# A change to a kernel

A Trainium2 kernel in Tile. Each change is traced through the code before it is run; then its result is given, and at the end why.

## The inputs

From the reference program:

~~~python
D_MODEL = 1024
BATCH = 1
SEQ = 512
DEPTH = 2
GRID_W = 64
CTX_LEN = 256
N_EVEN = (DEPTH + 1) // 2
N_ODD = DEPTH // 2
HEAD_DIM_A = 64
E_A = D_MODEL
HEADS_A = E_A // HEAD_DIM_A
E_B = D_MODEL
LORA_W = 64
LORA_A = 64
SHORT_CONV = 3
E_C = 2 * D_MODEL
CONF_CONV = 31
PROJ_EVEN = 4 * E_A + 4 * E_B
EVEN_SPLITS = [E_A, 2 * E_A, 3 * E_A, 4 * E_A, 4 * E_A + E_B, 4 * E_A + 2 * E_B, 4 * E_A + 3 * E_B]
RMS_EPS = 1e-6
LN_EPS = 1e-5
GN_EPS = 64e-5
kernel_name = "hybrid_rwkv7_shortconv_conformer_dit"
_drawn_inputs = setup_inputs
def setup_inputs(seed: int = 0) -> dict:
    key = jax.random.key(seed)
    ks = iter(jax.random.split(key, 40))
    nrm = lambda shape, s: jax.random.normal(next(ks), shape, jnp.float32) * s
    uni = lambda shape, lo, hi: jax.random.uniform(next(ks), shape, jnp.float32, lo, hi)
    D = D_MODEL
    return {
        "x": nrm((BATCH, SEQ, D), 1.0),
        "c": nrm((BATCH, D), 1.0),
        "ctx": nrm((BATCH, CTX_LEN, D), 1.0),
        "c_ctx": nrm((D,), 1.0),
        "mod_w": nrm((DEPTH, D, 3 * D), 0.5 * D ** -0.5),
        "mod_b": nrm((DEPTH, 3 * D), 0.01),
        "g_pre": 1.0 + nrm((DEPTH, D), 0.02),
        "g_post": 1.0 + nrm((DEPTH, D), 0.02),
        "ev_w_in": nrm((N_EVEN, D, PROJ_EVEN), D ** -0.5),
        "ev_w_out": nrm((N_EVEN, E_A + E_B, D), (E_A + E_B) ** -0.5),
        "ev_mu_rkv": uni((N_EVEN, 3, E_A), 0.0, 1.0),
        "ev_mu_wa": uni((N_EVEN, 2, D), 0.0, 1.0),
        "ev_w0": uni((N_EVEN, 2, E_A), -6.0, -0.5),
        "ev_w1": nrm((N_EVEN, 2, D, LORA_W), D ** -0.5),
        "ev_w2": nrm((N_EVEN, 2, LORA_W, E_A), 0.5 * LORA_W ** -0.5),
        "ev_a0": nrm((N_EVEN, 2, E_A), 0.1),
        "ev_a1": nrm((N_EVEN, 2, D, LORA_A), D ** -0.5),
        "ev_a2": nrm((N_EVEN, 2, LORA_A, E_A), 0.5 * LORA_A ** -0.5),
        "ev_k_k": 0.85 + nrm((N_EVEN, E_A), 0.05),
        "ev_k_a": 1.0 + nrm((N_EVEN, E_A), 0.05),
        "ev_r_k": nrm((N_EVEN, 2, HEADS_A, HEAD_DIM_A), 0.1),
        "ev_lnx_w": 1.0 + nrm((N_EVEN, E_A), 0.02),
        "ev_lnx_b": nrm((N_EVEN, E_A), 0.01),
        "ev_sc_w": nrm((N_EVEN, SHORT_CONV, E_B), SHORT_CONV ** -0.5),
        "od_w_in": nrm((N_ODD, D, 3 * E_C), D ** -0.5),
        "od_dw_w": nrm((N_ODD, CONF_CONV, E_C), CONF_CONV ** -0.5),
        "od_dw_b": nrm((N_ODD, E_C), 0.01),
        "od_ln_w": 1.0 + nrm((N_ODD, E_C), 0.02),
        "od_ln_b": nrm((N_ODD, E_C), 0.01),
        "od_w_out": nrm((N_ODD, E_C, D), E_C ** -0.5),
    }
def setup_inputs(seed=0):
    import zlib
    import numpy as np
    out = dict(_drawn_inputs(seed))
    spreads = {}
    factors = {'mod_b': 3.266,
     'g_pre': 3.867,
     'g_post': 6.965,
     'ev_mu_wa': 3.896,
     'ev_w1': 6.425,
     'ev_w2': 6.448,
     'ev_a0': 7.632,
     'ev_k_k': 22.088,
     'ev_k_a': 2.817,
     'ev_lnx_w': 200.0,
     'ev_lnx_b': 200.0,
     'od_dw_b': 8.0,
     'od_ln_w': 133.541,
     'od_ln_b': 200.0,
     'ctx': 3.237,
     'c_ctx': 7.036}
    for name, (base, spread) in spreads.items():
        noise = np.random.default_rng([zlib.crc32(name.encode()), seed]).standard_normal(out[name].shape)
        drawn = base * np.exp(spread * noise) if base else spread * noise
        out[name] = __import__('jax').numpy.asarray(drawn.astype(out[name].dtype))
    for name, factor in factors.items():
        out[name] = (out[name] * factor).astype(out[name].dtype)
    return out
~~~

## The kernel

This version passes the check below. Parts that the changes do not touch are left out, as marked.

~~~python
import math
from contextlib import ExitStack, nullcontext
import concourse.bass as bass
import concourse.tile as tile
from concourse import mybir
from concourse._compat import with_exitstack
F32 = mybir.dt.float32
F32R = mybir.dt.float32r
AF = mybir.ActivationFunctionType
ALU = mybir.AluOpType
PSUM = bass.MemoryType.PSUM
DRAM = bass.MemoryType.DRAM
P = 128
D = 1024
KT = 8
SEQ = 512
CTX = 256
TOK = CTX + SEQ
NPAIR = 8
CH = 64
NCTX = CTX // CH
NLAT = SEQ // CH
NCH = NCTX + NLAT
EC = 2048
NDFT = 79
NPROD = 119
LIGHT_AFTER = ((0, None, 0), (None, 1, 4))
HEAVY_AFTER = ((3, None, 3, 2), (5, None, None, None))
CONV_AFTER = (0, 2, 7, 6)
PA_ORDER = ((0, 1), (1, 0), (1, 1), (0, 0))
HEAVY = ("ANB", "ANBV")
STAGE = ("KLSMHVvF", "OPLSMHF", "OSPLMHFC")
FILL_R = (0, 0, 2, 3, 4, 4, 4, 4)
FILL_Z = (0, 1, 1, 1, 3, 3, 3, 3)
ZR = (slice(0, 64), slice(64, 128))
KAPPA = math.exp(-0.5)
RMS_EPS = 1e-6
LN_EPS = 1e-5
GN_EPS = 64e-5
COLS = ([("c", 8), ("c_ctx", 8)],
# ... lines 41 to 45 left out
def kernel_body(ctx: ExitStack, tc: tile.TileContext, I: dict, out: bass.AP):
    nc = tc.nc
    V, S, G, T = nc.vector, nc.scalar, nc.gpsimd, nc.tensor
    def mm(o, lhsT, rhs, start, stop):
        env["pe"] = T.matmul(o, lhsT, rhs, start=start, stop=stop)
        return env["pe"]
    def mm3(o, ah, al, bh, bl, start, stop, go=mm):
        go(o, ah, bh, start, False)
        go(o, ah, bl, False, False)
        go(o, al, bh, False, stop)
    cp = ctx.enter_context(tc.tile_pool(name="cp", bufs=1))
    dp = ctx.enter_context(tc.tile_pool(name="dp", bufs=1, space=DRAM))
    def const(name, shape, dt=F32):
        return cp.tile(shape, dt, tag=name, name=name)
    ident = const("ident", [P, P])
# ... lines 61 to 77 left out
    for gi, grp in enumerate(COLS):
        colt.append(const(f"cols{gi}", [P, sum(n for _, n in grp)]))
        off = 0
        for nm, n in grp:
            colpos[nm] = (gi, off, n)
            off += n
    def col(nm, j, n=1):
        gi, off, _ = colpos[nm]
        return colt[gi][:, off + j : off + j + n]
    s2 = const("s2", [P, KT, 2])
    modc0 = const("modc0", [P, 16, 2])
    gsc0 = const("gsc0", [P, 8, 2])
# ... lines 90 to 93 left out
    ysp = dp.tile([16, P, SEQ], F32, tag="ysp", name="ysp")
    psp = dp.tile([NPAIR, 4, P, SEQ], F32, tag="psp", name="psp")
    x1d = dp.tile([4, P, D], F32, tag="x1d", name="x1d")
    h0d = dp.tile([NPAIR, P, P], F32, tag="h0d", name="h0d")
    dwd = dp.tile([NPROD, EC], F32, tag="dwd", name="dwd")
    gvd = dp.tile([2, D], F32, tag="gvd", name="gvd")
    ps = ctx.enter_context(tc.tile_pool(name="ps", bufs=1, space=PSUM))
    w_in = I["ev_w_in"][0]
    wo = I["ev_w_out"][0]
    ORDER = list(range(8, 16)) + list(range(8))
    env = {"lo": V, "first": False}
    def bank(name, tag):
        return ps.tile([P, 512], F32, tag=tag, name=name, bufs=2 if tag in ("at", "zo") else 1)
    def hilo(src, raw, hi, lo, eng=nc.sync):
        if eng:
            eng.dma_start(raw if len(src.shape) == 2 else raw.rearrange("p (k c) -> p k c", c=src.shape[2]), src)
        else:
            raw = src
        S.copy(hi, raw)
        env["lo"].tensor_tensor(out=lo, in0=raw, in1=hi, op=ALU.subtract)
        return hi, lo
    def outproj(m0, tags, ks, held, early=lambda k: (None, None, None), between={}):
        acc = [[bank(f"o{m0 + m}{n}", tags[2 * m + n]) for n in range(2)] for m in range(2)]
        for k in ks:
            y, yr, ws = early(k)
            if y is None:
                y = op.tile([P, 512], F32R, tag="y", name=f"y{m0}_{k}", bufs=4)
# ... lines 121 to 123 left out
            else:
                if yr is None:
                    yr = op.tile([P, 256], F32, tag="yr", name=f"yr{m0}_{k}", bufs=4)
                hilo(ysp[k, :, m0 * P : m0 * P + 2 * P], yr, yh, yl)
            if k not in held:
                if ws is None:
                    ws = [op.tile([P, D], F32, tag="wr", name=f"wr{m0}_{k}", bufs=3)] + [
                        op.tile([P, D], F32R, tag="w", name=f"w{x}{m0}_{k}", bufs=6) for x in "hl"]
                held[k] = hilo(wo[k * P : (k + 1) * P, :], *ws)
            wh, wl = held[k]
            for m in range(2):
                ms = slice(m * P, (m + 1) * P)
                for n in range(2):
                    ns = slice(n * 512, n * 512 + 512)
                    mm3(acc[m][n], yh[:, ms], yl[:, ms], wh[:, ns], wl[:, ns], k == ks[0], k == ks[-1])
            if k in between:
                between[k]()
        return acc
    l0, rs = ExitStack(), ExitStack()
    flip = {"mm": 0, "at": 0}
    I32 = mybir.dt.int32
    RMAGIC = float(0x5F3759DF - (1 << 22) - (1 << 31))
    def ps_mm(name):
        flip["mm"] ^= 1
        return ps.tile([P, 512], F32, tag=f"mm{flip['mm']}", name=name)
    def ps_at(name):
        return ps.tile([P, 512], F32, tag="at", name=name, bufs=2)
    cvp = l0.enter_context(tc.tile_pool(name="cvp", bufs=1, reuse_waits="tile"))
    hlp = rs.enter_context(tc.tile_pool(name="hlp", bufs=1, reuse_waits="tile", side="right"))
    wp = rs.enter_context(tc.tile_pool(name="wp", bufs=2, reuse_waits="tile", side="right"))
    wk = l0.enter_context(tc.tile_pool(name="wk", bufs=1, reuse_waits="tile"))
    NBUF = {"tmp": 3, "bon": 3, "AR": 6, "BK": 2, "BKt": 4, "UV": 2, "E": 2, "PC0": 4, "PC1": 4, "rnq": 2,
            "H": 2}
    SIZE = {"AR": D, "BK": 1536, "BKt": D, "UV": 2 * D, "O": 768, "X": D, "E": 4 * D, "P": 528, "H": 256, "HP": 256,
            "h0": 256, "PC0": 8, "PC1": 8, "rnq": 48, "xtmp": 144}
    def w(tag, name, dt=F32):
        return wk.tile([P, SIZE.get(tag, 512)], dt, tag=tag, name=name, bufs=NBUF.get(tag, 1))
    def ch3(t, x=CH):
        return t.rearrange("p (c x) -> p c x", x=x)
    def small(name, shape):
        return cvp.tile(shape, F32, tag=name, name=name)
# ... lines 165 to 174 left out
    mwB = [cvp.tile([P, SEQ], F32, tag=f"{t}{z}", name=f"mwb{t}{z}") for t in ("tanhl", "xal") for z in range(2)]
    lorl = []
    hlat = tuple(hlp.tile([P, KT, SEQ], F32R, tag=t, name=t) for t in ("hlh", "hll"))
    hlp.tile([P, 8], F32, tag="pad", name="padh")
    E0 = w("E", "hctx", F32R).rearrange("p (a k c) -> p a k c", a=2, k=KT)
    hch, hcl = E0[:, 0], E0[:, 1]
    E1 = w("E", "ectx")
    G.memset(sg[:, :, 0:66:65], 0.0)
    uhs = [ps.tile([P, 512], F32, tag=f"uh{i}", name=f"uh{i}") for i in range(2)]
    half = {}
    def hc(nmh, j):
        return hcol[:, half[nmh] + j : half[nmh] + j + 1]
    def start():
        def rows(gi, eng):
            rw = w(("P", "kk", "kd", "a")[gi], f"rows{gi}")
            n_all = 0
            for nm, n in COLS[gi]:
                src = colsrc[nm]
                while len(src.shape) > 1:
                    src = src.rearrange("a b -> (a b)" if len(src.shape) == 2 else "a b c -> (a b c)")
                eng.dma_start(rw[n_all : n_all + n, 0:P], src.rearrange("(a b) -> a b", b=P))
                n_all += n
            return rw, n_all
        def turn(gi, rw, n_all):
            pt = ps_at(f"rowsT{gi}")
            T.transpose(pt[:, :n_all], rw[:n_all, 0:P], ident[:n_all, :n_all])
            V.tensor_copy(colt[gi], pt[:, :n_all])
        turn(0, *rows(0, nc.scalar))
        S.activation(s2[:, :, 0], col("c", 0, 8), AF.Silu)
        S.activation(s2[:, :, 1], col("c_ctx", 0, 8), AF.Silu)
        dft = w("xtmp", "dft")[:31, :NPROD]
        tokt = [w("AR", f"tok{j}") for j in range(6)]
        for j in range(6):
            nc.sync.dma_start(tokt[j], I["ctx"][0, j * P : (j + 1) * P, :] if j < 2 else
                              I["x"][0, (j - 2) * P : (j - 1) * P, :])
        uvt = [w("UV", f"uvt{k}") for k in range(2)]
        mws = [E1[:, D * q : D * q + D] for q in range(4)] + [w("X", "mw4"), uvt[1][:, D : 2 * D]]
        hp = [t[:, 0:D] for t in uvt] + [w(t, f"hp{k}")[:, 0:D] for k, t in enumerate(("BKt",) * 4 + ("BK",) * 2)]
        for j in range(6):
            rs = ss6[:, 8 + j : 9 + j]
            sq_ = S.activation(hp[7], tokt[j], AF.Square, accum_out=ss6[:, j : j + 1])
            S.activation(rs, ss6[:, j : j + 1], AF.Sqrt, bias=epsr[:, 0:1], scale=1.0 / D)
            V.reciprocal(rs, rs)
            V.tensor_scalar(out=tokt[j], in0=tokt[j], scalar1=rs, scalar2=None, op0=ALU.mult)
        nc.gpsimd.dma_start(dft, I["dft"])
        whs = []
        for n in range(4):
            ns = slice(n * 512, n * 512 + 512)
            dww = w("lwh", "dww3") if n == 3 else cvp.tile([P, SEQ], F32, tag=("cg", "yb", "gz")[n], name=f"dww{n}")
            nc.gpsimd.dma_start(dww[:31], I["od_dw_w"][0, :, ns])
            pw = ps_mm(f"pwh{n}")
            mm(pw[:NPROD], dft, dww[:31], True, True)
            wh = w(("k_", "v_", "r_", "lwl")[n], f"wh{n}")
            with tc.issue_after(sq_.ins):
                S.copy(wh[:NPROD], pw[:NPROD])
            whs.append((ns, wh))
        rws = [rows(gi, nc.gpsimd) for gi in (1, 2, 3)]
        for ns, wh in whs:
            nc.gpsimd.dma_start(dwd[0 : NPROD - 1, ns], wh[: NPROD - 1])
        nc.gpsimd.dma_start(dwd[NPROD - 1 : NPROD, :], I["od_dw_b"])
        mp = ps.tile([P, 512], F32, tag="zo", name="mp", bufs=2)
        V.memset(mp, 0.0)
        mps = []
        for kt in range(KT):
            mwk = []
            for b in range(2):
                mw = mws[(2 * kt + b) % 6]
                env["last"] = nc.sync.dma_start(mw, I["mod_w"][0, kt * P : (kt + 1) * P, b * D : b * D + D])
                mwk.append(mw)
            go = pinned()
            for q in (2, 3, 0, 1):
                mp_ = go(mp[32 * q : 32 * q + 2, :], s2[:, kt, :], mwk[q // 2][:, q % 2 * 512 : q % 2 * 512 + 512],
                         kt == 0, kt == KT - 1)
            mps.append(mp_.ins)
        with tc.issue_after(env["last"].ins):
            first_w["k0"] = load_w(8, "k0")
            first_w["k1"] = early_w(9, mws[1])
        with tc.issue_after(mps[4]):
            for gi in range(3):
                turn(gi + 1, *rws[gi])
        mrow = E1[:, 0:512]
        V.tensor_copy(mrow[:, 0:256], mp[:, 0:256])
        S.copy(mrow[:, 256:512], mp[:, 256:512])
        mt = ps_at("mt")
        for j in range(4):
            T.transpose(mt[:, j * P : (j + 1) * P], mrow[:, j * P : (j + 1) * P], ident)
        V.tensor_tensor(out=modc0.rearrange("p (q j) b -> p q j b", q=4),
                        in0=mt.rearrange("p (j q x) -> p q j x", j=4, q=4)[:, :, :, 0:2],
                        in1=col("mod_b0", 0, 16).rearrange("p (q j) -> p q j", q=4).unsqueeze(3).to_broadcast([P, 4, 4, 2]),
                        op=ALU.add)
        V.scalar_tensor_tensor(out=gsc0, in0=modc0[:, 8:16, :], scalar=1.0,
                               in1=col("g_pre0", 0, 8).unsqueeze(2).to_broadcast([P, 8, 2]),
                               op0=ALU.add, op1=ALU.mult)
        for kt in range(KT):
            for c0, cn in ((0, 1), (257, 2), (771, 1)):
                G.memset(hp[kt][:, c0 : c0 + cn], 0.0)
        for kt in range(KT):
            for (j0, nj, o0) in ((0, 2, 1), (2, 4, 259)):
                pt = ps_mm(f"xt{kt}_{j0}")
                with tc.issue_after(mps[min(kt + 2, KT - 1)]):
                    for j in range(nj):
                        T.transpose(pt[:, j * P : (j + 1) * P], tokt[j0 + j][:, kt * P : (kt + 1) * P], ident)
                S.copy(hp[kt][:, o0 : o0 + nj * P], pt[:, : nj * P])
        for (z, n, d0) in ((1, CTX, 1), (0, SEQ, 259)):
            for kt in range(KT):
                hv = hp[kt][:, d0 : d0 + n]
                dh_, dl_ = (hch, hcl) if z else hlat
                S.activation(dh_[:, kt, :], hv, AF.Identity, scale=gsc0[:, kt, z : z + 1], bias=modc0[:, kt, z : z + 1])
                if z == 0 and kt % 2:
                    S.activation(hv, hv, AF.Identity, scale=gsc0[:, kt, z : z + 1], bias=modc0[:, kt, z : z + 1])
                else:
                    V.tensor_scalar(out=hv, in0=hv, scalar1=gsc0[:, kt, z : z + 1],
                                    scalar2=modc0[:, kt, z : z + 1], op0=ALU.mult, op1=ALU.add)
                V.tensor_tensor(out=dl_[:, kt, :], in0=hv, in1=dh_[:, kt, :], op=ALU.subtract)
        V.tensor_scalar(out=omu, in0=col("mu_rkv", 0, 24), scalar1=-1.0, scalar2=1.0, op0=ALU.mult, op1=ALU.add)
        V.tensor_scalar(out=hmu, in0=col("mu_rkv", 0, 24), scalar1=0.5, scalar2=None, op0=ALU.mult)
        V.tensor_scalar(out=owa, in0=col("mu_wa", 0, 16), scalar1=-1.0, scalar2=1.0, op0=ALU.mult, op1=ALU.add)
        V.tensor_scalar(out=hwa, in0=col("mu_wa", 0, 16), scalar1=0.5, scalar2=None, op0=ALU.mult)
        V.tensor_scalar(out=hka, in0=col("k_a", 0, 8), scalar1=0.5, scalar2=None, op0=ALU.mult)
        V.tensor_scalar(out=oka, in0=hka, scalar1=-1.0, scalar2=1.0, op0=ALU.mult, op1=ALU.add)
        ho = 0
        for nmh, nh in (("w0", 16), ("a0", 16), ("lnx_w", 8), ("lnx_b", 8), ("sc_w", 24)):
            V.tensor_scalar(out=hcol[:, ho : ho + nh], in0=col(nmh, 0, nh), scalar1=0.5, scalar2=None, op0=ALU.mult)
            half[nmh] = ho
            ho += nh
        return hp
    def start_w1():
        w1 = []
        for x, tags in (("w", ("tmp", "tmp")), ("a", ("tmp", "r_"))):
            w1.append([w(t, f"{x}1{b}").rearrange("p (k z r) -> p k z r", k=4, z=2) for b, t in enumerate(tags)])
            for b in range(2):
                for z in range(2):
                    nc.sync.dma_start(w1[-1][b][:, :, z, :],
                                        I[f"ev_{x}1"][0, z, 512 * b : 512 * b + 512].rearrange("(k p) r -> p k r", p=P))
        nc.sync.dma_start(blk, I["blk"])
        nc.sync.dma_start(ctr, I["ctr"])
        nc.sync.dma_start(maskE, I["maskE"])
        nc.sync.dma_start(scm, I["scm"])
        return w1
    def lora(hp, w1, between):
        pwl, pal = (ps.tile([P, 512], F32, tag="zo", name=n, bufs=2) for n in ("pwl", "pal"))
        pwc = ps_at("pwc")
        for kt in range(KT):
            h1 = hp[kt][:, 1:771]
            dh = w("AR", f"dh{kt}")[:, 0:770]
            V.tensor_tensor(out=dh, in0=hp[kt][:, 0:770], in1=hp[kt][:, 2:772], op=ALU.add)
            for (zi, pl) in ((0, pwl), (1, pal)):
                xw = E1[:, (2 * kt + zi) % 4 * D : (2 * kt + zi) % 4 * D + 770]
                S.activation(xw, h1, AF.Copy, scale=owa[:, zi * 8 + kt : zi * 8 + kt + 1])
                V.scalar_tensor_tensor(out=xw, in0=dh, scalar=hwa[:, zi * 8 + kt : zi * 8 + kt + 1], in1=xw,
                                       op0=ALU.mult, op1=ALU.add)
                lhs = w1[zi][kt // 4][:, kt % 4].rearrange("p a b -> p (a b)")
                mm(pl, lhs, xw[:, 258:770], kt == 0, kt == KT - 1)
                mm(pwc[:, zi * CTX : (zi + 1) * CTX], lhs, xw[:, 0:CTX], kt == 0 and zi == 0, kt == KT - 1 and zi == 1)
            if kt % 2:
                between()
        lorl.extend([cvp.tile([P, SEQ], F32R, tag=f"{t}{z}", name=f"{t}{z}") for z in range(2)] for t in ("tanhl", "xal"))
        S.activation(lorc[0], pwc[:, 0:CTX], AF.Tanh)
        S.copy(lorc[1], pwc[:, CTX : 2 * CTX])
        for i, pl in enumerate((pwl, pal)):
            t, th = w("tmp", f"lor{i}"), w("tmp", f"lorh{i}", F32R)
            S.activation(t, pl, AF.Copy if i else AF.Tanh)
            S.copy(th, t)
            for z in range(2):
                rows, hr, lr = (slice(64 * x, 64 * x + 64) for x in (z, i, 1 - i))
                S.copy(lorl[i][z][hr], th[rows])
                V.tensor_tensor(out=lorl[i][z][lr], in0=t[rows], in1=th[rows], op=ALU.subtract)
    def lo_for(nm):
        env["lo"] = V
    def w_half(src, name):
        raw = wp.tile([P, 512], F32, tag="wr", name="wr" + name, bufs=2)
        hi, lo = (wp.tile([P, 512], F32R, tag="w" + x, name=f"w{x}{name}", bufs=3) for x in "hl")
        with tc.high_priority() if env["first"] else nullcontext():
            return hilo(src, raw, hi, lo)
    def early_w(cb, raw):
        res = []
        for b in range(2):
            t = w("AR", f"wk1{b}", F32R)
            src = w_in[512 * b : 512 * b + 512, cb * P : (cb + 1) * P].rearrange("(k p) c -> p k c", p=P)
            res.append(hilo(src, raw[:, 512 * b : 512 * b + 512], t[:, 0:512], t[:, 512:1024]))
        return res
    def load_w(cb, name):
        lo_for(name)
        src = w_in[:, cb * P : (cb + 1) * P].rearrange("(k p) c -> p k c", p=P)
        return [w_half(src[:, 4 * b : 4 * b + 4, :], f"{name}{b}") for b in range(2)]
    def proj(wt, o, h):
        for kt in range(KT):
            ks = slice(kt % 4 * P, kt % 4 * P + P)
            wh, wl = wt[kt // 4]
            mm3(o, wh[:, ks], wl[:, ks], h[0][:, kt, :], h[1][:, kt, :], kt == 0, kt == KT - 1)
    def shifted(pl, res, p, which):
        j, n = which * 8 + p, pl.shape[1]
        S.activation(res, pl, AF.Copy, scale=omu[:, j : j + 1])
        V.scalar_tensor_tensor(out=res[:, 1:n], in0=pl[:, 0 : n - 1], scalar=hmu[:, j : j + 1],
                               in1=res[:, 1:n], op0=ALU.mult, op1=ALU.add)
        V.scalar_tensor_tensor(out=res[:, 0 : n - 1], in0=pl[:, 1:n], scalar=hmu[:, j : j + 1],
                               in1=res[:, 0 : n - 1], op0=ALU.mult, op1=ALU.add)
    def project(p, which, rc=None, between=None):
# ... lines 373 to 384 left out
        rl = cvp.tile([P, SEQ], F32, tag=tag, name="l" + nm)
        shifted(pl, rl, p, which)
        nc.gpsimd.dma_start(psp[p, which], rl)
    def state(lat, x):
        ps_ = [x] if lat else [2 * x, 2 * x + 1]
        m = SEQ // len(ps_)
        return {"lat": lat, "nm": ("l" if lat else "c") + str(x), "p": x,
                "parts": [(p, slice(j * m, (j + 1) * m)) for j, p in enumerate(ps_)]}
    def prep_ctx(b, between=None, st=None, kinds=(1, 2), inner=None):
        st = st or state(False, b)
        for which in kinds:
            st["rkv"[which]] = t = w("rkv"[which] + "_", "rkv"[which] + st["nm"])
            for p, cs in st["parts"]:
                project(p, which, t[:, cs], inner)
                if between:
                    between()
        return st
    def prep_lat(p):
        st = state(True, p)
        st["H"] = w("h0", f"h0_{p}")[:, 0:P].rearrange("p (z x) -> p z x", z=2)
        for which in (1, 2, 0):
            t = w("rkv"[which] + "_", "rkv"[which] + st["nm"])
            nc.gpsimd.dma_start(t, psp[p, which])
            st["rkv"[which]] = t
        nc.gpsimd.dma_start(st["H"], h0d[p].rearrange("p (z x) -> p z x", z=2))
        return st
    def anchored(st, i):
        es = ExitStack()
        if st is not None and i is not None:
            for x in st["anc"][min(i, len(st["anc"]) - 1)]:
                es.enter_context(tc.issue_after(x))
        return es
    def rsqrt(y, hx, u):
        V.tensor_scalar(out=y.bitcast(I32), in0=hx.bitcast(I32), scalar1=-0.5, scalar2=RMAGIC, op0=ALU.mult, op1=ALU.add)
        for _ in range(3):
            V.tensor_tensor(out=u, in0=y, in1=y, op=ALU.mult)
            V.tensor_tensor(out=u, in0=u, in1=hx, op=ALU.mult)
            V.scalar_tensor_tensor(out=y, in0=u, scalar=1.5, in1=y, op0=ALU.subtract, op1=ALU.mult)
    def light(st, an=None):
        la = LIGHT_AFTER[an is not None and an["lat"]]
        with anchored(an, la[0]):
            light0(st)
        for z in range(2):
            with anchored(an, la[z + 1]):
                lightz(st, z)
    def light0(st):
        lat, nm, parts = st["lat"], st["nm"], st["parts"]
        k_, r_ = st["k"], st.get("r")
# ... lines 433 to 449 left out
        def low_(i, z, name):
            pl = ps_at(name)
            if lat:
                mm(pl, lwh[:, i, z, :], lorl[i][z], True, False)
                mm(pl, lwl[:, i, z, :], lorl[i][z], False, True)
            else:
                rows = slice(64 * z, 64 * z + 64)
                for lw, (_, cs) in zip(lws, parts):
                    mm(pl[:, cs], lw[rows, i, :], lorc[i][rows, :], True, True)
            return pl
# ... lines 460 to 466 left out
        rw = w("rnq", "rnq" + nm)
        rq, hx, ru = (rw[:, 16 * i : 16 * i + 16] for i in range(3))
        V.tensor_scalar(out=hx, in0=ct.rearrange("p (a b) -> p a b", b=32)[:, :, 0], scalar1=1e-24, scalar2=0.5,
                        op0=ALU.max, op1=ALU.mult)
# ... lines 471 to 473 left out
        kk = w("kk", "kk" + nm)
# ... lines 475 to 481 left out
    bufs = {}
    def buf(tag, st, z=0):
        key = (tag, st["lat"], st["p"] % 2, z)
        if key not in bufs:
            if tag == "E" and not st["lat"]:
                t = E1[:, st["p"] % 2 * 2 * D : st["p"] % 2 * 2 * D + 2 * D]
            else:
                t = w(tag, "%s%d%d%d" % key)
            bufs[key] = t.rearrange("p (h q x) -> p h q x", h=2, q=16) if tag == "E" else ch3(t, P)
        return bufs[key]
    def lightz(st, z):
        lat, nm, parts, low, kk = (st[x] for x in ("lat", "nm", "parts", "low", "kk"))
        k_, r_, bon = st["k"], st.get("r"), st.get("bon")
# ... lines 495 to 511 left out
        S.activation(cumf, cumf, AF.Exp, scale=-0.5 * KAPPA)
        PC = w(f"PC{z}", f"PC{nm}{z}")
        S.copy(PC, cum[:, :, 64])
        st["PC"].append(PC)
        kd = w("kd", f"kd{nm}{z}")
        for p, cs in parts:
            S.activation(kd[:, cs], a[:, cs], AF.Identity, scale=hka[:, p : p + 1], bias=oka[:, p : p + 1])
        V.tensor_tensor(out=kd, in0=kd, in1=k_, op=ALU.mult)
# ... lines 520 to 527 left out
        V.scalar_tensor_tensor(out=a, in0=a, scalar=1.0, in1=kk, op0=ALU.add, op1=ALU.mult)
        AR = ch3(w("AR", f"AR{nm}{z}"), P)
        BK = ch3(w("BK", f"BK{nm}{z}"), 3 * CH)
# ... lines 531 to 542 left out
        V.scalar_tensor_tensor(out=BK[:, :, ZR[1]], in0=ba, scalar=0.5, in1=iPr, op0=ALU.mult, op1=ALU.mult)
        V.tensor_tensor(out=BK[:, :, ZR[0]], in0=kdc, in1=iPr[:, :, ::-1] if z else iPr, op=ALU.mult)
# ... lines 545 to 547 left out
    def pinned(behind=()):
        prev = []
        def go(o, lhsT, rhs, start=True, stop=True, op=mm):
            e = op(o, lhsT, rhs, start, stop)
            if not prev:
                for x in behind:
                    tc.add_manual_dep(e.ins, x.ins.name,
                                      mybir.DependencyInfo(mybir.DependencyClass.Sync, mybir.DependencyReason.DATA),
                                      reason="both banks free")
            if prev:
                tc.add_manual_dep(e.ins, prev[-1].name,
                                  mybir.DependencyInfo(mybir.DependencyClass.NoSync, mybir.DependencyReason.DATA),
                                  reason="written order")
            prev[:] = [e.ins]
            return e
        return go
    def tr(o, a, idn, start, stop):
        return T.transpose(o, a, idn)
    def kb(BK, h, c):
        return BK[ZR[h], c, h * CH : h * CH + P]
    def heavy(st, an=None):
        ha = (None,) * 4 if an is None else HEAVY_AFTER[an["lat"]]
        lat, nm = st["lat"], st["nm"]
        UV = buf("UV", st)
        E = buf("E", st)
        st["UV"], st["E"], st["BKt"] = UV, E, [buf("BKt", st, z) for z in range(2)]
        def pa():
            for gi, (z, g) in enumerate(PA_ORDER if lat else ((0, 0), (1, 0))):
                with anchored(an, ha[gi if lat else 2 * gi]):
                    AR, BK = st["AR"][z], st["BK"][z]
# ... lines 578 to 589 left out
        def pb():
            for z in range(2):
                pbs = [ch3(ps_at(f"pb{nm}{z}{h}")) for h in range(2)]
                go = pinned(st["ev"] if lat else ())
                st["ev"] = []
                for c in range(NLAT):
                    for h in (1, 0):
                        go(pbs[h][:, c, :], kb(st["BK"][z], h, c), ident[ZR[h], ZR[h]], op=tr)
                for h in range(2):
                    st["ev"].append(S.copy(st["BKt"][z][:, :, ZR[h]], pbs[h]))
        def nt():
            for h in range(2):
                for b in range(2):
                    rs = slice(64 * (1 - h) + 32 * b, 64 * (1 - h) + 32 * b + 32)
                    S.copy(Nt[rs], E[rs, h, :, 32 * b : 32 * b + 32])
        def pv():
            pv, v_ = ch3(ps_at(f"pv{nm}")), st["v"]
            for c in range(NLAT):
                for h in range(2):
                    mm(pv[ZR[h], c, :], v_[ZR[h], c * CH : (c + 1) * CH], ctr[ZR[h], ZR[h]], True, True)
            for z in range(2):
                for h in range(2):
                    src = pv[ZR[h]].rearrange("p (j c) x -> p j c x", j=2)
                    dst = UV[ZR[h], z * NLAT : (z + 1) * NLAT, ZR[h]].rearrange("p (j c) x -> p j c x", j=2)
                    S.copy(dst, src if lat or not z else src[:, :, ::-1, :])
        def po():
            if lat:
                bon = st["bon"]
                pb = ps_at("pbon" + nm)
                mm(pb, blk, bon, True, True)
                V.scalar_tensor_tensor(out=bon, in0=pb, scalar=0.5, in1=st["v"], op0=ALU.mult, op1=ALU.mult)
# ... lines 621 to 623 left out
    def solve(st):
        nm, E = st["nm"], st["E"]
        Xt = w("X", "X" + nm)
        X = Xt.rearrange("p (a b) -> p a b", b=32)
        Yt = w("Y", "Y" + nm)
        Y = Yt.rearrange("p (a b) -> p a b", b=16)
# ... lines 630 to 642 left out
        nm, E, Y = st["nm"], st["E"], st["Y"]
# ... lines 644 to 665 left out
    def chain_ctx(st, i):
        UV, E, BKt, AR, PC = (st[x] for x in ("UV", "E", "BKt", "AR", "PC"))
        nm, b, uh, H = st["nm"], st["p"], uhs[0], st.get("H")
        def four(t):
            return t[:, 0:256].rearrange("p (k x) -> p k x", x=CH)
        Hn = four(w("H", f"H{nm}_{i}"))
        st["H"] = Hn
        zo = ps.tile([P, 512], F32, tag="zo", name=f"zo{nm}_{i}", bufs=2)
# ... lines 674 to 689 left out
        def pc(k, i):
            return PC[k // 2][:, 4 * (1 - k % 2 if k // 2 else k % 2) + i :][:, 0:1]
# ... lines 692 to 705 left out
    def scale_H(st, H, i):
        t = w("HP", f"HP{st['nm']}_{i}")[:, 0:P].rearrange("p (z x) -> p z x", z=2)
        for z in range(2):
            S.activation(t[:, z, :], H[:, z, :], AF.Copy, scale=st["PC"][z][:, i : i + 1])
        return t
    def chain_lat(st, i):
        nm, p = st["nm"], st["p"]
        UV, E, BKt, AR, PC = st["UV"], st["E"], st["BKt"], st["AR"], st["PC"]
# ... lines 714 to 717 left out
        H, HP = st["H"], st["HP"]
        cs = (i, nch - 1 - i)
        O = st["O"]
        zo = ps.tile([P, 4, CH], F32, tag="zo", name=f"zo{nm}_{i}", bufs=2)
# ... lines 722 to 757 left out
    def gate(p, cb, nm):
        wt = load_w(cb + p, f"{nm}{p}")
        pz = ps_mm(f"p{nm}{p}")
        proj(wt, pz, hlat)
        g = cvp.tile([P, SEQ], F32, tag="gz", name=f"g{nm}{p}")
        S.activation(g, pz, AF.Tanh, scale=0.5)
        V.scalar_tensor_tensor(out=g, in0=g, scalar=1.0, in1=pz, op0=ALU.add, op1=ALU.mult)
        return g
    def finish(st):
# ... lines 767 to 769 left out
        rw = wk.tile([P, 32], F32, tag="orq", name=f"orq{p}")
        S.activation(ch3(sq), O3, AF.Square)
        V.tensor_reduce(rw[:, 0:8], ch3(sq), mybir.AxisListType.X, ALU.add)
        V.tensor_scalar(out=rw[:, 0:8], in0=rw[:, 0:8], scalar1=0.5 / CH, scalar2=0.5 * GN_EPS, op0=ALU.mult, op1=ALU.add)
        rsqrt(rw[:, 8:16], rw[:, 0:8], rw[:, 16:24])
        V.tensor_tensor(out=O3, in0=O3, in1=rw[:, 8:16].unsqueeze(2).to_broadcast([P, 8, CH]), op=ALU.mult)
        po = ps.tile([P, 512], F32, tag="zo", name=f"po{p}", bufs=2)
        go = pinned()
# ... lines 778 to 783 left out
        V.scalar_tensor_tensor(out=oT, in0=po, scalar=hc("lnx_w", p), in1=oT, op0=ALU.mult, op1=ALU.add)
        V.scalar_tensor_tensor(out=oT, in0=oT, scalar=hc("lnx_b", p), in1=gz, op0=ALU.add, op1=ALU.mult)
        nc.gpsimd.dma_start(ysp[p], oT)
    def fill(p):
        project(p, 0)
        gz = gate(p, 24, "za")
        nc.gpsimd.dma_start(psp[p, 3], gz)
    def after(anchor):
        return tc.issue_after(anchor) if anchor is not None else nullcontext()
    def conv_branch(p, an=None):
# ... lines 794 to 798 left out
        cg = cvp.tile([P, SEQ], F32, tag="cg", name=f"cg{p}")
# ... lines 800 to 804 left out
        V.tensor_tensor(out=cx[:, :, 1:65], in0=ch3(pxb), in1=ch3(cg), op=ALU.mult)
        yb = cvp.tile([P, SEQ], F32, tag="yb", name=f"yb{p}")
# ... lines 807 to 814 left out
        V.tensor_tensor(out=yb, in0=pbg, in1=yb, op=ALU.mult)
        with after(anchors[3]):
            gz = gate(p, 56, "zb")
        V.tensor_tensor(out=yb, in0=yb, in1=gz, op=ALU.mult)
        nc.gpsimd.dma_start(ysp[8 + p], yb)
    first_w = {}
    hp = start()
# ... lines 822 to 824 left out
    lorc = [lorc_[:, 0:CTX], lorc_[:, CTX : 2 * CTX]]
    mws = [w(t, f"mwr{i}")[:, 0:512] for i, t in enumerate(("O", "lwh", "bon", "bon"))]
    mv = {"n": 0}
    def home(g, q):
        if g % 2:
            return mws[q]
        return mwB[q] if g < 8 else E1[:, 2 * D + 512 * q : 2 * D + 512 * q + 512]
    def rest():
        n = mv["n"]
        mv["n"] += 1
        if n:
            g = n - 1
            half_, kt = g // 8, g % 8
            if kt == 0:
                mv["acc"] = uhs[0] if half_ == 0 else ps.tile([P, 512], F32, tag="zo", name="mpb", bufs=2)
                V.memset(mv["acc"], 0.0)
            go = pinned()
            qs = (3, 2, 1, 0) if g % 2 else (0, 1, 2, 3)
            with tc.issue_after(env["pe"].ins):
                for q in qs:
                    with tc.high_priority() if q != qs[0] else nullcontext():
                        go(mv["acc"][32 * q : 32 * q + 2, :], s2[:, kt, :], home(g, q), kt == 0, kt == KT - 1)
            if kt == KT - 1:
                rested(half_, mv["acc"])
        for g in ((n + 1,) if n else (0, 1)):
            for q in ((0, 1, 2, 3), (3, 2, 1, 0))[g % 2] if g < 16 else ():
                u = 4 * (g // 8) + q
                layer, c0 = (0, 2 * D + 512 * u) if u < 2 else (1, 512 * (u - 2))
                src = I["mod_w"][layer, g % 8 * P : (g % 8 + 1) * P, c0 : c0 + 512]
                if g < 2:
                    with tc.issue_after(env["last"].ins):
                        nc.sync.dma_start(home(g, q), src)
                else:
                    nc.gpsimd.dma_start(home(g, q), src)
    def rested(half_, acc):
        row = w("HP", f"mrow{half_}")
        mt = ps_at(f"mr{half_}")
        for b in range(2):
            S.copy(row, acc[:, 256 * b : 256 * b + 256])
            for j in range(2):
                T.transpose(mt[:, (2 * b + j) * P : (2 * b + j + 1) * P], row[:, j * P : (j + 1) * P], ident)
        src = mt.rearrange("p (j q x) -> p q j x", j=4, q=4)[:, :, :, 0]
        for dst, u0, n, bias in (((gate0, 0, 2, col("mod_b0", 16, 8)), (modc1[:, 0:8], 2, 2, col("mod_b1", 0, 8)))
                                 if half_ == 0 else ((modc1[:, 8:24], 0, 4, col("mod_b1", 8, 16)),)):
            V.tensor_tensor(out=dst.rearrange("p (q j) -> p q j", q=n), in0=src[:, u0 : u0 + n],
                            in1=bias.rearrange("p (q j) -> p q j", q=n), op=ALU.add)
        if half_ == 0:
            V.memset(acc, 0.0)
    def fills(x):
        for p in range(8):
            if FILL_R[p] == x:
                project(p, 0)
            if FILL_Z[p] == x:
                gz = gate(p, 24, "za")
                nc.gpsimd.dma_start(psp[p, 3], gz)
    sts = [prep_ctx(0, rest)]
    lora(*first, rest)
    env["first"] = True
    light(sts[0])
    sts.append(prep_ctx(1, rest, kinds=(1,), inner=rest))
    heavy(sts[0])
    sts[0]["pv"]()
# ... lines 887 to 894 left out
    for s in range(12):
# ... lines 896 to 902 left out
        if s == 11:
            finish(st)
            break
        env["first"] = s < 4
        for x in STAGE[(s >= 2) + (s >= 4)]:
            if x == "S":
# ... lines 909 to 914 left out
            elif x == "K":
                sts.append(prep_ctx(s + 2, kinds=(1,)))
            elif x == "V":
                prep_ctx(s + 2, st=sts[s + 2], kinds=(2,))
            elif x == "v":
                sts[s + 2]["pv"]()
            elif x == "P" and s < 10:
                sts.append(prep_lat(s - 2))
            elif x == "L" and s < 10:
                light(sts[s + 2], st)
            elif x == "H" and s < 10:
                heavy(sts[s + 2], st)
            elif x == "F":
# ... lines 928 to 930 left out
            elif x == "C":
                conv_branch(s - 3, st["anchor"])
                if s == 10:
                    rs.close()
                    op = rs.enter_context(tc.tile_pool(name="op", bufs=1, reuse_waits="tile", side="right"))
# ... lines 936 to 950 left out
    held = {}
# ... lines 952 to 971 left out
    op.tile([P, 8], F32, tag="pad", name="pado")
    l0.close()
    with ExitStack() as l1:
        lp = l1.enter_context(tc.tile_pool(name="lp", bufs=1, reuse_waits="tile"))
        BUFS = {"wz": 4, "wa": 10, "wb": 10, "pt": 2, "xr": 8, "a": 4, "pr": 4, "raw": 3}
        def lt(tag, name, dt=F32):
            return (lq if tag in ("xr", "pr") else lp).tile([P, 512 if tag in ("a", "pr") else D], dt, tag=tag, name=name,
                                                            bufs=BUFS[tag])
        def split(src, name, tag):
            raw = lt("raw", name + "r")
            return hilo(src, raw, *(lt(tag, name + x, F32R) for x in "hl"))
        def big(name, shape, dt=F32):
            return lp.tile(shape, dt, tag=name, name=name)
        def dense(name):
            flip["mm"] = (flip["mm"] + 1) % 4
            return bank(name, ("mm0", "mm1", "uh0", "uh1")[flip["mm"]])
        def rstd(ssq, eps):
            r_ = S.activation(ssq[:, 2:3], ssq[:, 2:3], AF.Sqrt, bias=epsr[:, eps : eps + 1], scale=1.0 / D)
            V.reciprocal(ssq[:, 3:4], ssq[:, 2:3])
            return r_
        def gate_rows(layer):
            g = lq.tile([P, D], F32, tag="gg", name="gg1") if layer else lt("wz", "gg0")
            nc.gpsimd.dma_start(g, gvd[layer].unsqueeze(0).to_broadcast([P, D]))
            return g
        def post(m, pss, gg):
            xr = lt("wz", f"x{m}")
            nc.gpsimd.dma_start(xr, I["x"][0, m * P : (m + 1) * P, :])
            ssq = lp.tile([P, 4], F32, tag="ssq", name=f"ssqa{m}", bufs=4)
            t = lp.tile([P, D], F32, tag="pt", name=f"pta{m}", bufs=2)
# ... lines 1001 to 1011 left out
        def norm(m, x1):
            ssq = lp.tile([P, 4], F32, tag="ssq", name=f"ssqb{m}", bufs=4)
            xn = lp.tile([P, D], F32, tag="pt", name=f"xn{m}", bufs=2)
# ... lines 1015 to 1043 left out
        V.tensor_tensor(out=dfl, in0=dfw, in1=dfh, op=ALU.subtract)
        nc.gpsimd.dma_start(dbe, I["dbe"])
        nc.gpsimd.dma_start(dinv, I["dinv"])
        def rows(m):
            norm(m, post(m, acc0[m], gg))
        order2 = ORDER[-3:] + ORDER[:-3]
# ... lines 1050 to 1056 left out
            def forward():
                px = [bank(f"px{n}{m}{s}", "zo") for s in range(2)]
                for s in range(2):
                    tp(px[s][:NPROD], dfh, ahl[s], True, False)
                for s in range(2):
                    tp(px[s][:NPROD], dfl, ahl[s], False, True)
                for s in range(2):
                    V.scalar_tensor_tensor(out=pr[s][:NPROD], in0=px[s][:NPROD], scalar=dbe[:, 0:1],
                                           in1=What[:, n * 512 : n * 512 + 512], op0=ALU.add, op1=ALU.mult)
            def back():
                pc = bank(f"pc{n}{m}", "at")
                for b in range(2):
                    bs = slice(256 * b, 256 * b + 256)
                    for s in range(2):
                        tp(pc[64 * s : 64 * s + 64, bs], dinv, pr[s][:NPROD, bs])
                cr = cres[m][n // 2][:, (n % 2) * 512 : (n % 2) * 512 + 512]
                S.copy(cr, pc)
                V.bn_stats(stats[:, m, n, :], cr)
# ... lines 1075 to 1078 left out
        def weights(n):
            for part, tag in ((1, "wa"), (0, "wb")):
                for kt in range(0, KT, 2):
                    c0 = part * EC + n * 512
                    src = w1_in[kt * P : (kt + 2) * P, c0 : c0 + 512].rearrange("(a p) c -> p a c", p=P)
                    w = split(src, f"wc{n}{part}{kt}", tag)
                    for q in range(2):
                        ws[part, kt + q] = [t[:, q * 512 : q * 512 + 512] for t in w]
        def products(n, m):
            ms = slice(m * P, (m + 1) * P)
            pp = []
            for part in (1, 0):
                pu = dense(f"pu{n}{m}{part}")
                for kt in range(KT):
                    wh, wl = ws[part, kt]
                    mm3(pu, h1h[:, kt, ms], h1l[:, kt, ms], wh, wl, kt == 0, kt == KT - 1, mm if n + m < 2 else tp)
                pp.append(pu)
                if late:
                    late.pop(0)()
            return pp
        def gated(n, m, pp):
            a = lt("a", f"a{n}{m}")
            S.activation(a, pp[0], AF.Sigmoid)
            V.tensor_tensor(out=a, in0=pp[1], in1=a, op=ALU.mult)
            ah = lt("wz", f"ah{n}{m}", F32R)
            ahl = [ah[:, 512 * s : 512 * s + 512] for s in range(2)]
            for s in range(2):
                hr, lr = slice(64 * s, 64 * s + 64), slice(64 - 64 * s, 128 - 64 * s)
                S.copy(ahl[s][hr], a[hr])
                V.tensor_tensor(out=ahl[s][lr], in0=a[hr], in1=ahl[s][hr], op=ALU.subtract)
            return ahl
# ... lines 1110 to 1118 left out
        lq = rs.enter_context(tc.tile_pool(name="lq", bufs=1, reuse_waits="tile", side="right"))
        What = lq.tile([NPROD, EC], F32, tag="What", name="What")
# ... lines 1121 to 1131 left out
        for m in range(4):
            mv = lp.tile([P, 4], F32, tag="mv", name=f"mv{m}", bufs=2)
# ... lines 1134 to 1168 left out
        lq.tile([P, 8], F32, tag="pad", name="padq")
# ... lines 1170 to 1172 left out
        ssqs = [lp.tile([P, 4], F32, tag="ssq", name=f"ssqc{m}", bufs=4) for m in range(4)]
        svs = [lp.tile([P, 2, 512], F32, tag="pt", name=f"sv{q}", bufs=2) for q in range(2)]
        KEEP = 4
        for n in range(2):
            sl = slice(n * 512, n * 512 + 512)
            acc = [dense(f"f{n}{m}") if n == 0 else bank(f"f{n}{m}", ("at", "zo")[m // 2]) for m in range(4)]
            wf = {}
            def go(j, m):
                yh, yl = ys[j]
                ms = slice(m * P, (m + 1) * P)
                wh, wl = (t[:, (j % 2) * 512 : (j % 2) * 512 + 512] for t in wf[j // 2])
                mm3(acc[m], yh[:, ms], yl[:, ms], wh, wl, j == 0, j == 15)
# ... lines 1185 to 1211 left out
def _consts():
    import numpy as np
    f = np.float32
    ident = np.eye(P, dtype=f)
# ... lines 1216 to 1221 left out
    for h in range(2):
        k, b = (slice(64 * x, 64 * x + 64) for x in (h, 1 - h))
        m[:, h, 0, :64] = np.tile(i < j, (2, 1))
        m[:, h, 0, 64:] = np.tile(i <= j, (2, 1))
# ... lines 1226 to 1244 left out
        gr, gi = np.cos(th * (15 - q)), -np.sin(th * (15 - q))
# ... lines 1246 to 1259 left out
_INS = ["x", "c", "ctx", "c_ctx", "mod_w", "mod_b", "g_pre", "g_post", "ev_w_in", "ev_w_out", "ev_mu_rkv",
        "ev_mu_wa", "ev_w0", "ev_w1", "ev_w2", "ev_a0", "ev_a1", "ev_a2", "ev_k_k", "ev_k_a", "ev_r_k",
        "ev_lnx_w", "ev_lnx_b", "ev_sc_w", "od_w_in", "od_dw_w", "od_dw_b", "od_ln_w", "od_ln_b", "od_w_out"]
def kernel(**inputs):
# ... lines 1264 to 1272 left out
    for name, a in every.items():
        a = _np.ascontiguousarray(a)
        arrays[f"in_{name}_dram"] = a
        aps[name] = nc.dram_tensor(f"in_{name}_dram", a.shape, _mybir.dt.from_np(a.dtype), kind="ExternalInput").ap()
    out = nc.dram_tensor("out_0_dram", (1, SEQ, D), F32, kind="ExternalOutput").ap()
# ... lines 1278 to 1282 left out
~~~

## The check

Each version is built for the chip and then run in the instruction-level simulator with its race detector on. The run must end, and the outputs must be finite and agree with the reference within bounds. A version can fail by a data race, a semaphore race, a deadlock, NaN or inf, wrong values, a read of memory that it has not written, or a refusal by the build. The simulator fills memory that was never written with NaN and refuses most reads of bytes that still belong to an earlier tile. Tile gives a tile its slot at its first write; tiles of one tag take their slots in the order in which the code first writes them, while other ready work may be reordered; a deadlock over slots is found when the kernel is built. The race detector takes semaphore waits and drains, with what follows from them, as order. Queue order serves between TensorE's matmuls and transposes, except in the row-tile case below; on another engine it does not order a compute instruction's write after an earlier compute instruction's read, whatever the distance. It also counts as data races, when nothing orders them, two engines on one PSUM bank and 32-partition quadrant, reads included; two matmuls from different row tiles of one tiling mode into one bank and quadrant; and two Pool instructions in which different Q7 cores both read or both write the same 16 partitions, the cores being counted from each operand's start partition. A wait on an engine's compute instruction covers its earlier compute instructions. Most reads of SBUF or PSUM bytes last written under another tensor's name are refused, padding included.

## Change 1, to the kernel above

~~~diff
--- before.py
+++ after.py
@@ -186,7 +186,7 @@
         return hcol[:, half[nmh] + j : half[nmh] + j + 1]
     def start():
         def rows(gi, eng):
-            rw = w(("P", "kk", "kd", "a")[gi], f"rows{gi}")
+            rw = w(("P", "k_", "v_", "r_")[gi], f"rows{gi}")
             n_all = 0
             for nm, n in COLS[gi]:
                 src = colsrc[nm]
@@ -222,70 +222,79 @@
             ns = slice(n * 512, n * 512 + 512)
             dww = w("lwh", "dww3") if n == 3 else cvp.tile([P, SEQ], F32, tag=("cg", "yb", "gz")[n], name=f"dww{n}")
             nc.gpsimd.dma_start(dww[:31], I["od_dw_w"][0, :, ns])
-            pw = ps_mm(f"pwh{n}")
+            pw = ps_mm(f"pwh{n}") if n % 2 else uhs[n // 2]
             mm(pw[:NPROD], dft, dww[:31], True, True)
-            wh = w(("k_", "v_", "r_", "lwl")[n], f"wh{n}")
+            wh = w(("kk", "kd", "a", "lwl")[n], f"wh{n}")
             with tc.issue_after(sq_.ins):
                 S.copy(wh[:NPROD], pw[:NPROD])
             whs.append((ns, wh))
         rws = [rows(gi, nc.gpsimd) for gi in (1, 2, 3)]
-        for ns, wh in whs:
-            nc.gpsimd.dma_start(dwd[0 : NPROD - 1, ns], wh[: NPROD - 1])
-        nc.gpsimd.dma_start(dwd[NPROD - 1 : NPROD, :], I["od_dw_b"])
-        mp = ps.tile([P, 512], F32, tag="zo", name="mp", bufs=2)
-        V.memset(mp, 0.0)
-        mps = []
-        for kt in range(KT):
-            mwk = []
-            for b in range(2):
-                mw = mws[(2 * kt + b) % 6]
-                env["last"] = nc.sync.dma_start(mw, I["mod_w"][0, kt * P : (kt + 1) * P, b * D : b * D + D])
-                mwk.append(mw)
-            go = pinned()
-            for q in (2, 3, 0, 1):
-                mp_ = go(mp[32 * q : 32 * q + 2, :], s2[:, kt, :], mwk[q // 2][:, q % 2 * 512 : q % 2 * 512 + 512],
-                         kt == 0, kt == KT - 1)
-            mps.append(mp_.ins)
-        with tc.issue_after(env["last"].ins):
-            first_w["k0"] = load_w(8, "k0")
-            first_w["k1"] = early_w(9, mws[1])
-        with tc.issue_after(mps[4]):
-            for gi in range(3):
-                turn(gi + 1, *rws[gi])
-        mrow = E1[:, 0:512]
-        V.tensor_copy(mrow[:, 0:256], mp[:, 0:256])
-        S.copy(mrow[:, 256:512], mp[:, 256:512])
-        mt = ps_at("mt")
-        for j in range(4):
-            T.transpose(mt[:, j * P : (j + 1) * P], mrow[:, j * P : (j + 1) * P], ident)
-        V.tensor_tensor(out=modc0.rearrange("p (q j) b -> p q j b", q=4),
-                        in0=mt.rearrange("p (j q x) -> p q j x", j=4, q=4)[:, :, :, 0:2],
-                        in1=col("mod_b0", 0, 16).rearrange("p (q j) -> p q j", q=4).unsqueeze(3).to_broadcast([P, 4, 4, 2]),
-                        op=ALU.add)
-        V.scalar_tensor_tensor(out=gsc0, in0=modc0[:, 8:16, :], scalar=1.0,
-                               in1=col("g_pre0", 0, 8).unsqueeze(2).to_broadcast([P, 8, 2]),
-                               op0=ALU.add, op1=ALU.mult)
+        first_w["spectra"] = whs
+        mods = I["mod_w"][0, :, 0 : 2 * D].rearrange("p (s a c) -> p s a c", s=2, a=2)
+        def mod_half(a, at):
+            mp = ps.tile([P, 512], F32, tag="zo", name=f"mp{a}", bufs=2)
+            V.memset(mp[0:64], 0.0)
+            mps = []
+            for kt in range(KT):
+                mw = mws[(at + kt) % 6].rearrange("p (s c) -> p s c", s=2)
+                env["last"] = nc.sync.dma_start(mw, mods[kt * P : (kt + 1) * P, :, a])
+                go = pinned()
+                for q in range(2):
+                    mp_ = go(mp[32 * q : 32 * q + 2, :], s2[:, kt, :], mw[:, q], kt == 0, kt == KT - 1)
+                mps.append(mp_.ins)
+            return mp, mps
+        def mod_cols(a, mp):
+            mrow = w("bon", f"mrow{a}")[0:64]
+            V.tensor_copy(mrow[:, 0:256], mp[0:64, 0:256])
+            S.copy(mrow[:, 256:512], mp[0:64, 256:512])
+            mt = ps.tile([P, 512], F32, tag="zo", name=f"mt{a}", bufs=2)
+            for j in range(4):
+                T.transpose(mt[:, j * 64 : (j + 1) * 64], mrow[:, j * P : (j + 1) * P], ident[0:64, 0:64])
+            sl = slice(4 * a, 4 * a + 4)
+            V.tensor_tensor(out=modc0.rearrange("p (s k) b -> p s k b", s=2)[:, :, sl],
+                            in0=mt[:, 0:256].rearrange("p (j s x) -> p s j x", j=4, s=2)[:, :, :, 0:2],
+                            in1=col("mod_b0", 0, 16).rearrange("p (s k) -> p s k", s=2)[:, :, sl].unsqueeze(3)
+                            .to_broadcast([P, 2, 4, 2]), op=ALU.add)
+            V.scalar_tensor_tensor(out=gsc0[:, sl], in0=modc0[:, 8 + 4 * a : 12 + 4 * a, :], scalar=1.0,
+                                   in1=col("g_pre0", 4 * a, 4).unsqueeze(2).to_broadcast([P, 4, 2]),
+                                   op0=ALU.add, op1=ALU.mult)
+        def turned(a, mps):
+            for kt in range(4 * a, 4 * a + 4):
+                for i, (j0, nj, o0) in enumerate(((0, 2, 1), (2, 4, 259))):
+                    pt = uhs[i]
+                    with tc.issue_after(mps[min(2 * (kt % 4) + 2, KT - 1)]):
+                        for j in range(nj):
+                            T.transpose(pt[:, j * P : (j + 1) * P], tokt[j0 + j][:, kt * P : (kt + 1) * P], ident)
+                    S.copy(hp[kt][:, o0 : o0 + nj * P], pt[:, : nj * P])
+        def made(a):
+            for kt in range(4 * a, 4 * a + 4):
+                for (z, n, d0) in ((1, CTX, 1), (0, SEQ, 259)):
+                    hv = hp[kt][:, d0 : d0 + n]
+                    dh_, dl_ = (hch, hcl) if z else hlat
+                    S.activation(dh_[:, kt, :], hv, AF.Identity, scale=gsc0[:, kt, z : z + 1], bias=modc0[:, kt, z : z + 1])
+                    if z == 0 and kt % 2:
+                        S.activation(hv, hv, AF.Identity, scale=gsc0[:, kt, z : z + 1], bias=modc0[:, kt, z : z + 1])
+                    else:
+                        V.tensor_scalar(out=hv, in0=hv, scalar1=gsc0[:, kt, z : z + 1],
+                                        scalar2=modc0[:, kt, z : z + 1], op0=ALU.mult, op1=ALU.add)
+                    V.tensor_tensor(out=dl_[:, kt, :], in0=hv, in1=dh_[:, kt, :], op=ALU.subtract)
         for kt in range(KT):
             for c0, cn in ((0, 1), (257, 2), (771, 1)):
                 G.memset(hp[kt][:, c0 : c0 + cn], 0.0)
-        for kt in range(KT):
-            for (j0, nj, o0) in ((0, 2, 1), (2, 4, 259)):
-                pt = ps_mm(f"xt{kt}_{j0}")
-                with tc.issue_after(mps[min(kt + 2, KT - 1)]):
-                    for j in range(nj):
-                        T.transpose(pt[:, j * P : (j + 1) * P], tokt[j0 + j][:, kt * P : (kt + 1) * P], ident)
-                S.copy(hp[kt][:, o0 : o0 + nj * P], pt[:, : nj * P])
-        for (z, n, d0) in ((1, CTX, 1), (0, SEQ, 259)):
-            for kt in range(KT):
-                hv = hp[kt][:, d0 : d0 + n]
-                dh_, dl_ = (hch, hcl) if z else hlat
-                S.activation(dh_[:, kt, :], hv, AF.Identity, scale=gsc0[:, kt, z : z + 1], bias=modc0[:, kt, z : z + 1])
-                if z == 0 and kt % 2:
-                    S.activation(hv, hv, AF.Identity, scale=gsc0[:, kt, z : z + 1], bias=modc0[:, kt, z : z + 1])
-                else:
-                    V.tensor_scalar(out=hv, in0=hv, scalar1=gsc0[:, kt, z : z + 1],
-                                    scalar2=modc0[:, kt, z : z + 1], op0=ALU.mult, op1=ALU.add)
-                V.tensor_tensor(out=dl_[:, kt, :], in0=hv, in1=dh_[:, kt, :], op=ALU.subtract)
+        mp, mps = mod_half(0, 0)
+        with tc.issue_after(mps[2]):
+            for gi in range(3):
+                turn(gi + 1, *rws[gi])
+        mod_cols(0, mp)
+        turned(0, mps)
+        with tc.issue_after(env["last"].ins):
+            first_w["k0"] = load_w(8, "k0")
+            first_w["k1"] = early_w(9, mws[2])
+        mp, mps = mod_half(1, 3)
+        made(0)
+        turned(1, mps)
+        mod_cols(1, mp)
+        made(1)
         V.tensor_scalar(out=omu, in0=col("mu_rkv", 0, 24), scalar1=-1.0, scalar2=1.0, op0=ALU.mult, op1=ALU.add)
         V.tensor_scalar(out=hmu, in0=col("mu_rkv", 0, 24), scalar1=0.5, scalar2=None, op0=ALU.mult)
         V.tensor_scalar(out=owa, in0=col("mu_wa", 0, 16), scalar1=-1.0, scalar2=1.0, op0=ALU.mult, op1=ALU.add)
@@ -878,6 +887,9 @@
                 gz = gate(p, 24, "za")
                 nc.gpsimd.dma_start(psp[p, 3], gz)
     sts = [prep_ctx(0, rest)]
+    for ns, wh in first_w["spectra"]:
+        nc.gpsimd.dma_start(dwd[0 : NPROD - 1, ns], wh[: NPROD - 1])
+    nc.gpsimd.dma_start(dwd[NPROD - 1 : NPROD, :], I["od_dw_b"])
     lora(*first, rest)
     env["first"] = True
     light(sts[0])
~~~

### Trace

1. The diff, hunk by hunk.
 - `rows`: the raw column tiles move from tags "kk", "kd", "a" to "k_", "v_", "r_".
 - Spectra: `pw` is `uhs[0]`, `mm1`, `uhs[1]`, `mm0` for n = 0..3. `wh` goes to "kk", "kd", "a", "lwl". The `dwd` stores move behind `prep_ctx(0, rest)`.
 - Modulation: it becomes two halves, `mod_half(0, 0)` and `mod_half(1, 3)`, tag "zo", memset on `mp[0:64]`, with `mw` from the six-entry `mws`.
 - `mod_cols`: `mrow` on "bon", `mt` on "zo", and 64-wide transposes.
 - `turned` and `made`: token transposes through `uhs`, with the modulation split by kt. Both read `tokt` or `hp`.
 - Weights: `early_w(9, mws[2])` replaces `mws[1]`, and sits between the halves.

2. Row tiles. `rows3` holds "r_" until `turn(3, ...)`. Next on that tag is `start_w1`'s `("tmp", "r_")` tile. `k_` and `v_` are next taken by `prep_ctx(0)`. The turns carry `tc.issue_after(mps[2])` of the first half and read only DMA data, so these slots are given back. Closed.

3. Spectra tiles. Does anything take "kk", "kd", "a" or "lwl" before the moved stores read `wh`? Printed takers of the first three are `light0` and `lightz`, run from `light(sts[0])`, which follows the stores. "lwl" has no printed taker in `prep_ctx` or `rest`; `mws` after start takes "O", "lwh", "bon", "bon". Part of `project` and of lines 822 to 824 is left out. The stores read `wh[: NPROD - 1]`, written by `S.copy(wh[:NPROD], ...)`. The last `dwd` row comes from `od_dw_b`. Nothing open on the printed lines.

4. PSUM of the spectra and tokens. `uhs[0]` is written by a matmul on 119 partitions, copied out, then overwritten by transposes in `turned`. For i = 0 they write 256 columns and `pt[:, :256]` is read; for i = 1, 512 and 512. Every byte read was written under that name. The next printed user is `rest`, which does `V.memset(mv["acc"], 0.0)` on `uhs[0]` first. Tile orders copy against transpose on the same tile, so no bank conflict between engines comes from here. What the chain does with `uhs` is left out.

5. Shapes of the halves. `mods` is [1024, s=2, a=2, c=512], and `mods[kt rows, :, a]` is [128, 2, 512]. `mw` is a 1024-column slot seen as [128, 2, 512]. Matmul q writes `mp[32q : 32q+2, :]`, one bank of 512 columns. Rows 2..31 and 34..63 stay zero from the memset: as the Trainium skill's PSUM page says, the first matmul of a group clears bits and not data. `mod_cols` reads only 0:64. Transpose j puts [128, 64] at columns 64j, so a column is 64j + 32s + x, which matches `"p (j s x)"` with x = 32. `modc0` [128, 16, 2] seen as (s=2, k=8), sliced 4a..4a+3, gives [128, 2, 4, 2] on output and both inputs after the permutation (s, j, x). Correct.

6. Slots of "zo" (2) and "bon" (3). Order on "zo": mp0, mt0, mp1, mt1. mp1 takes mp0's slot, free once `mrow` is filled; mt1 follows mt0. On "bon": mrow0, mrow1, then the two `mwr` tiles, the second of which takes mrow0's slot after its transposes. No cycle.

7. Ring of `mws`. First half, kt = 0..7: entries 0,1,2,3,4,5,0,1. Second half, (3 + kt) % 6: kt=0 → 3, kt=1 → 4, kt=2 → 5, kt=3 → 0, kt=4 → 1, kt=5 → 2, kt=6 → 3, kt=7 → 4. Between the halves `early_w(9, mws[2])` loads weights into entry 2, which is `E1[:, 2D : 3D]`. So the second half's kt=5 DMA overwrites those bytes and has to wait for `early_w`'s readers: `S.copy(hi, raw)` and the subtract on `env["lo"]`.

8. When can those readers run? The copy writes `t = w("AR", f"wk1{b}", F32R)`, for b = 0 and 1. "AR" has `NBUF` 6, and `tokt = [w("AR", f"tok{j}") for j in range(6)]` fills all six. The first write of `wk10` therefore needs a token tile to be released, hence all of that tile's readers. The readers of each `tokt[j]` are the transposes of kt = 0..3 in `turned(0, mps)` and of kt = 4..7 in `turned(1, mps)`.

9. When can the last of these run? In `turned(1, mps)` `mps` is the second half's list. The anchor is `mps[min(2 * (kt % 4) + 2, KT - 1)]`: kt=4 → 2, kt=5 → 4, kt=6 → 6, kt=7 → 7. Both anchor and transposes are TensorE instructions, so the `issue_after` edge applies. All six token tiles are read at kt=6 and kt=7, behind `mps[6]` and `mps[7]`.

10. Does `mps[6]` need `mps[5]`? All trips accumulate into the same rows of `mp1`, so kt=6 follows kt=5. The kt=5 matmul reads `mws[2]` and needs its DMA. The circle is: kt=5 DMA into `mws[2]` → waits for `S.copy` into `wk10` → waits for an "AR" slot → waits for the kt=6 and kt=7 transposes → behind `mps[6]` and `mps[7]` → behind the kt=5 matmul → waits for the kt=5 DMA.

11. Could reordering break it? The scheduler can move other ready work past the waiting copy, but every link here is a data dependency, a slot, or an explicit edge. A seventh "AR" slot does not exist, and `early_w` is printed in full. The version before had the same copy waiting on the tokens. There `early_w(9, mws[1])` came after the last `mod_w` load, though, and `mrow = E1[:, 0:512]` did not touch `mws[1]`. The token transposes hung only on matmuls whose loads were already issued, so its chain was open-ended.

12. Remaining places. `load_w(8, "k0")` uses the `wp` pool, with slots of its own. `made(0)` reads `hp[0..3]`, filled by `turned(0)`, and `gsc0[:, 0:4]`; `made(1)` follows `mod_cols(1)`. The pad memsets hit `hp[7]` after the squares that use it as scratch, ordered by Tile. No further fault.

13. Weighing. The circle of step 10 is certain on every schedule, and it is a slot deadlock that the build should find before any instruction runs. Nothing else found competes with it. The forecast is that the scheduler runs out of ready instructions with `wk10` waiting for an "AR" slot.

Verdict before the run: it deadlocks (chance of passing: 4 in 100).

### Result

The version deadlocked.

~~~text
DeadlockException: Deadlock detected!
Tile Yc1_2374 (needed by I-2376, InstDMACopy from kernel.py::640) is waiting for a slot of tag 'Y' of pool 'wk' (bufs=1); all of that tag's slots are held by Yc0_1313.
Tile wk10_335 (needed by I-337, InstTensorCopy from kernel.py::112) is waiting for a slot of tag 'AR' of pool 'wk' (bufs=6); all of that tag's slots are held by tok0_134, tok1_135, tok2_136, tok3_137, tok4_138, tok5_139.
Tile pcv0_638 (needed by I-639, InstMatmult from kernel.py::50) is waiting for a slot of tag 'mm1' of pool 'ps' (bufs=1); all of that tag's slots are held by plk0_520.
Tile wrk20_1019 (needed by I-1022, InstDMACopy from kernel.py::109) is waiting for a slot of tag 'wr' of pool 'wp' (bufs=2); all of that tag's slots are held by wrv10_704, wrv11_710.
Tile whv10_705 (needed by I-708, InstTensorCopy from kernel.py::112) is waiting for a slot of tag 'wh' of pool 'wp' (bufs=3); all of that tag's slots are held by whk01_330, whv00_627, whv01_633.
Tile lwc1lwl_1638 (needed by I-1640, InstDMACopy from kernel.py::456) is waiting for a slot of tag 'lwl' of pool 'wk' (bufs=1); all of that tag's slots are held by lwc0lwl_924.
Tile lwc1h0_1639 (needed by I-1644, InstDMACopy from kernel.py::456) is waiting for a slot of tag 'h0' of pool 'wk' (bufs=1); all of that tag's slots are held by lwc0h0_925.
If the tiles on a line above must be live at the same time, raise bufs= for their tag or give some of them another tag.
  line 1290, in kernel: with _tile.TileContext(nc) as tc:
~~~

## Trying a fix

Steps 7 to 10 found this circle. The message's `wk10_335` line is its "AR" link: six slots, held by `tok0_134` to `tok5_139`. The repair must issue every second-half load before `mws[2]` becomes the raw buffer, so only the `early_w` call moves behind `mod_half(1, 3)`.

~~~diff
--- before.py
+++ after.py
@@ -290,6 +290,7 @@
         with tc.issue_after(env["last"].ins):
             first_w["k0"] = load_w(8, "k0")
+        mp, mps = mod_half(1, 3)
+        with tc.issue_after(env["last"].ins):
             first_w["k1"] = early_w(9, mws[2])
-        mp, mps = mod_half(1, 3)
         made(0)
         turned(1, mps)
~~~

The kt=5 load of the second half now precedes the raw weights in `mws[2]`. It waits only for the first half's matmul, so the anchors complete, the token transposes run and "AR" slots come free for `wk10` and `wk11`. The weight load waits for the kt=5 matmul, which needs nothing from it. The other waiting tiles are likely downstream. A race or value fault hidden by the early stop remains the main risk, a moderate one. Chance of passing: 82 in 100.

The patched version passed the check.

The run confirms that moving the `early_w` call cures the deadlock for the check; the patched version was not run on a chip. The try's "must issue every second-half load" is too strong: only the kt=5 load reuses `mws[2]`, so a ring order that skips entry 2 should also do (not run). Given up is the "k1" weight load between the halves; "k0" stays there.

## Why change 1 failed

A scratch entry lent out inside a ring comes back only after its reader has run, and that reader needs a slot for its output. When every slot of that tag is held, enough holders must be released without waiting on the ring's next use of the entry. The rule follows from the code and from the stated rule that a tile takes its slot at its first write. Before the change, the order of the loads kept the two waits apart.

On a chip. The build stops while the instructions are being ordered, so no program exists and nothing reaches a chip.

The trace in hindsight. Steps 7 to 10 decided it, and the message confirms their slot link. Step 11's contrast holds too: before, `early_w(9, mws[1])` followed every `mod_w` load of `start`.

Step 3 leaned partly on left-out lines of `project` and those after `start()`. It also counted "a" among the tags with printed takers, but the call that makes the `a` of `lightz` is left out. Step 4 left the chain's use of `uhs` open. The build stop settles neither, but the patched version keeps both arrangements and passed the check. Step 8's list of readers was short: the squares and the in-place scaling read each `tokt[j]` too, but they come before the transposes and leave the circle as it is.

To carry over. When a loop of loads over a ring of scratch buffers is split and other work borrows one entry between the halves, follow that work's output to its slot. Check that enough holders of that tag's slots are released without waiting for the ring's next trip over the borrowed entry.
